# A change to a kernel

A Trainium2 kernel in Tile. Each change is traced through the code before it is run; then its result is given, and at the end why.

## The inputs

From the reference program:

~~~python
D_MODEL = 1024
BATCH = 1
SEQ = 512
DEPTH = 2
N_MIXERS = 2
N_POOL_LAYERS = (DEPTH + 1) // 2
N_ATTN_LAYERS = DEPTH // 2
POOL_WINDOWS = (2, 4, 8, 16)
N_POOL_GROUPS = len(POOL_WINDOWS)
POOL_GC = D_MODEL // N_POOL_GROUPS
HEAD_DIM = 64
N_HEADS = D_MODEL // HEAD_DIM
N_KV_HEADS = 4
N_GROUPS = N_HEADS // N_KV_HEADS
WINDOW = 128
BLOCK = 128
QKV_DIM = (N_HEADS + 2 * N_KV_HEADS) * HEAD_DIM
D_FF = 2816
CONV_W = 3
RMS_EPS = 1e-6
kernel_name = "hybrid_pool_swa_sink_alibi_convffn"
_drawn_inputs = setup_inputs
def setup_inputs(seed: int = 0) -> dict:
    key = jax.random.key(seed)
    ks = jax.random.split(key, 16)
    f32 = jnp.float32
    nrm = lambda k, shape, s: jax.random.normal(k, shape, f32) * s
    return {
        "x": nrm(ks[0], (BATCH, SEQ, D_MODEL), 1.0),
        "pool_w": nrm(ks[1], (N_POOL_LAYERS, N_POOL_GROUPS, POOL_GC, POOL_GC), POOL_GC ** -0.5),
        "pool_b": nrm(ks[2], (N_POOL_LAYERS, N_POOL_GROUPS, POOL_GC), 0.02),
        "pool_scale": 1.0 + nrm(ks[3], (N_POOL_LAYERS, D_MODEL), 0.05),
        "attn_w_qkv": nrm(ks[4], (N_ATTN_LAYERS, D_MODEL, QKV_DIM), D_MODEL ** -0.5),
        "attn_b_qkv": nrm(ks[5], (N_ATTN_LAYERS, QKV_DIM), 0.02),
        "attn_sinks": nrm(ks[6], (N_ATTN_LAYERS, N_HEADS), 0.5),
        "attn_w_o": nrm(ks[7], (N_ATTN_LAYERS, N_HEADS * HEAD_DIM, D_MODEL), (N_HEADS * HEAD_DIM) ** -0.5),
        "norm_mix": 1.0 + nrm(ks[8], (DEPTH, D_MODEL), 0.05),
        "norm_ffn": 1.0 + nrm(ks[9], (DEPTH, D_MODEL), 0.05),
        "ffn_w_in": nrm(ks[10], (DEPTH, D_MODEL, 2 * D_FF), D_MODEL ** -0.5),
        "ffn_conv_w": nrm(ks[11], (DEPTH, CONV_W, 2 * D_FF), CONV_W ** -0.5),
        "ffn_conv_b": nrm(ks[12], (DEPTH, 2 * D_FF), 0.02),
        "ffn_w_out": nrm(ks[13], (DEPTH, D_FF, D_MODEL), D_FF ** -0.5),
        "norm_f": 1.0 + nrm(ks[14], (D_MODEL,), 0.05),
    }
def setup_inputs(seed=0):
    import zlib
    import numpy as np
    out = dict(_drawn_inputs(seed))
    spreads = {}
    factors = {'pool_b': 2.841, 'attn_b_qkv': 4.116, 'attn_sinks': 3.635, 'ffn_conv_b': 3.384}
    for name, (base, spread) in spreads.items():
        noise = np.random.default_rng([zlib.crc32(name.encode()), seed]).standard_normal(out[name].shape)
        drawn = base * np.exp(spread * noise) if base else spread * noise
        out[name] = jnp.asarray(drawn.astype(out[name].dtype))
    for name, factor in factors.items():
        out[name] = (out[name] * factor).astype(out[name].dtype)
    return out
~~~

## The kernel

This version passes the check below. Lines that stand in the diff are not repeated here, as marked.

~~~python
from contextlib import ExitStack
import concourse.bass as bass
import concourse.tile as tile
from concourse import mybir
from concourse._compat import with_exitstack
from concourse.masks import make_identity
F32 = mybir.dt.float32
F32R = mybir.dt.float32r
I32 = mybir.dt.int32
AF = mybir.ActivationFunctionType
ALU = mybir.AluOpType
AX = mybir.AxisListType
P = 128
D = 1024
S = 512
NC = D // P
NT = S // P
WINDOWS = (2, 4, 8, 16)
BW = P + 16
FF = 2816
NF = FF // P
NFH = NF // 2
HD = 64
NH = 16
NKV = 4
EPS = 1e-6
MASKED = -1.0e32
V_PB = 0
V_PS = V_PB + NC
V_NM = V_PS + NC
V_NFF = V_NM + 2 * NC
V_NFIN = V_NFF + 2 * NC
V_BQKV = V_NFIN + NC
V_CW = V_BQKV + 12
V_CB = V_CW + 2 * 3 * 2 * NF
V_BV = V_CB + 2 * 2 * NF
# ... lines 37 to 52 stand in the diff
        T.matmul(ps, lhsT=wh, rhs=xl, start=False, stop=False, **kw)
        T.matmul(ps, lhsT=wl, rhs=xh, start=False, stop=stop, **kw)
    def weights(src, n, name):
        raw = wp.tile([P, 1024], F32, tag="raw", name=f"{name}_raw", bufs=3)
        nc.sync.dma_start(raw[:, :n], src)
        h = wp.tile([P, 1024], F32R, tag="wh", name=f"{name}_h")
        l = wp.tile([P, 1024], F32R, tag="wl", name=f"{name}_l")
        A.activation(h[:, :n], raw[:, :n], AF.Copy)
        V.tensor_tensor(l[:, :n], raw[:, :n], h[:, :n].bitcast(F32), ALU.subtract)
# ... lines 62 to 77 stand in the diff
    def col(i):
# ... lines 79 to 188 stand in the diff
        cw = [col(V_CW + (layer * 3 + t) * 2 * NF + m) for t in range(3)]
        t = fp.tile([P, S], F32, tag="t", name=f"{name}_t", bufs=4)
        A.activation(t, u, AF.Identity, bias=col(V_CB + layer * 2 * NF + m), scale=cw[2])
# ... lines 192 to 306 stand in the diff
            V.scalar_tensor_tensor(vv, ps, r[:, j : j + 1], vec[:, V_BV : V_BV + 256], ALU.mult, ALU.add)
            dh, dl = (t[:, j, : 8 * HD].rearrange("p (n z d) -> p n z d", n=4, z=2)[:, :, 1, :] for t in (vh, vl))
            v4 = vv.rearrange("p (n d) -> p n d", n=4)
            A.activation(dh, v4, AF.Copy)
# ... lines 311 to 391 stand in the diff
                mm3(ps, vw, px, i == 0, i == len(steps) - 1)
            p2 = ps.rearrange("p (a q) -> p a q", a=2)
# ... lines 394 to 426 stand in the diff
    from concourse.bass_utils import run_bass_kernel_spmd
    a = {k: np.asarray(v) for k, v in inputs.items()}
    def cols(v):
        v = v.reshape(-1, v.shape[-1] // P, P)
        return v.transpose(2, 0, 1).reshape(P, -1)
    b_qkv = a["attn_b_qkv"][0]
    vecs = np.concatenate(
        [
            cols(a["pool_b"].reshape(1, D)),
            cols(a["pool_scale"]),
            cols(a["norm_mix"]),
            cols(a["norm_ffn"]),
            cols(a["norm_f"].reshape(1, D)),
            cols(b_qkv.reshape(1, -1)),
            cols(a["ffn_conv_w"].reshape(6, 2 * FF)),
            cols(a["ffn_conv_b"]),
            np.broadcast_to(b_qkv[None, -256:], (P, 256)),
            np.broadcast_to(a["attn_sinks"], (P, NH)),
        ],
        axis=1,
    )
    def tiles(w, k, m):
        n = w.shape[1] // m
        return w.reshape(k, P, n, m).transpose(2, 1, 0, 3).reshape(n, P, k * m)
    x = a["x"][0]
    w_qkv = a["attn_w_qkv"][0]
    kq = tiles(w_qkv[:, :1280], NC, P)
    w_in = np.stack([tiles(w, NC, P).reshape(2, NF, P, D).transpose(1, 0, 2, 3) for w in a["ffn_w_in"]])
    w_out = np.stack([np.stack([tiles(w[i * FF // 2 : (i + 1) * FF // 2], NFH, P) for i in range(2)]) for w in a["ffn_w_out"]])
    arrays = {
        "x_tok": x,
        "x_t": x.reshape(S, NC, P).transpose(2, 1, 0),
        "vecs": vecs,
        "w_pool": a["pool_w"][0].reshape(4, 2, P, 256).transpose(2, 0, 1, 3).reshape(P, 2048),
        "w_kq": np.concatenate([kq[8:], kq[:8]]),
        "w_v": tiles(w_qkv[:, 1280:], NC, 256)[0],
        "w_o": tiles(a["attn_w_o"][0], NC, P),
        "w_in": w_in,
        "w_out": w_out,
    }
# ... lines 467 to 474 stand in the diff
~~~

## The check

Each version is built for the chip and then run in the instruction-level simulator with its race detector on. The run must end, and the outputs must be finite and agree with the reference within bounds. A version can fail by a data race, a semaphore race, a deadlock, NaN or inf, wrong values, a read of memory that it has not written, or a refusal by the build. The simulator fills memory that was never written with NaN and refuses most reads of bytes that still belong to an earlier tile. Tile gives a tile its slot at its first write; tiles of one tag take their slots in the order in which the code first writes them, while other ready work may be reordered; a deadlock over slots is found when the kernel is built. The race detector takes semaphore waits and drains, with what follows from them, as order. Queue order serves between TensorE's matmuls and transposes, except in the row-tile case below; on another engine it does not order a compute instruction's write after an earlier compute instruction's read, whatever the distance. It also counts as data races, when nothing orders them, two engines on one PSUM bank and 32-partition quadrant, reads included; two matmuls from different row tiles of one tiling mode into one bank and quadrant; and two Pool instructions in which different Q7 cores both read or both write the same 16 partitions, the cores being counted from each operand's start partition. A wait on an engine's compute instruction covers its earlier compute instructions. Most reads of SBUF or PSUM bytes last written under another tensor's name are refused, padding included.

## Change 1, to the kernel above

~~~diff
--- before.py
+++ after.py
@@ -37,16 +37,16 @@
 V_SINK = V_BV + 256
 NV = V_SINK + NH
 @with_exitstack
-def trunk(ctx: ExitStack, tc: tile.TileContext, x_tok, x_t, vecs, w_pool, w_kq, w_v, w_o, w_in, w_out, out):
+def trunk(ctx: ExitStack, tc: tile.TileContext, x_tok, x_t, vecs, w_pool, w_kq, w_v, w_o, w_in, w_out, out_a, out_b):
     nc = tc.nc
     V, A, G, T = nc.vector, nc.scalar, nc.gpsimd, nc.tensor
+    PSUM = bass.MemoryType.PSUM
     cst = ctx.enter_context(tc.tile_pool(name="cst", bufs=1))
     wp = ctx.enter_context(tc.tile_pool(name="wp", bufs=4))
     xp = ctx.enter_context(tc.tile_pool(name="xp", bufs=NC))
     sm = ctx.enter_context(tc.tile_pool(name="sm", bufs=2))
-    pp = ctx.enter_context(tc.tile_pool(name="pp", bufs=8, space=bass.MemoryType.PSUM))
-    def psum(name):
-        return pp.tile([P, S], F32, tag="ps", name=name)
+    def bank(pool, tag, n, name):
+        return pool.tile([P, S], F32, tag=tag, name=name, bufs=n)
     def mm3(ps, w, x, start, stop, **kw):
         (wh, wl), (xh, xl) = w, x
         T.matmul(ps, lhsT=wh, rhs=xh, start=start, stop=False, **kw)
@@ -62,16 +62,33 @@
         return h, l
     def part(w, k, m=P):
         return tuple(t[:, k * m : (k + 1) * m] for t in w)
+    def in_weights(layer, j, s):
+        return weights(w_in[layer, j, s], D, f"wi{layer}_{j}_{s}")
+    def out_weights(layer, half, m):
+        w = [
+            weights(w_out[layer, half, m, :, a * P : b * P], (b - a) * P, f"wo{layer}_{half}_{m}_{a}")
+            for a, b in ((0, 6), (6, NFH))
+        ]
+        return [part(w[k // 6], k % 6) for k in range(NFH)]
     first = tc.tile_pool(name="first", bufs=1)
     fst = first.__enter__()
     xt = fst.tile([P, NT, D], F32, name="xt")
     for i in range(NT):
         nc.sync.dma_start(xt[:, i, :], x_tok[i * P : (i + 1) * P, :])
     vec = cst.tile([P, NV], F32, name="vec")
-    nc.sync.dma_start(vec, vecs)
     wpool = []
-    for g in range(4):
-        wpool.append(weights(w_pool[:, g * 512 : (g + 1) * 512], 512, f"wpool{g}"))
+    for g in range(0, 4, 2):
+        raw = fst.tile([P, 1024], F32, name=f"wpool{g}_raw")
+        nc.sync.dma_start(raw, w_pool[:, g * 512 : (g + 2) * 512])
+        if g == 0:
+            nc.sync.dma_start(vec, vecs)
+        for i in range(2):
+            sl = slice(i * 512, (i + 1) * 512)
+            hh = fst.tile([P, 512], F32R, name=f"wpool{g + i}_h")
+            ll = fst.tile([P, 512], F32R, name=f"wpool{g + i}_l")
+            A.activation(hh, raw[:, sl], AF.Copy)
+            V.tensor_tensor(ll, raw[:, sl], hh.bitcast(F32), ALU.subtract)
+            wpool.append((hh, ll))
     h = [xp.tile([P, S], F32, tag="h", name=f"h{c}") for c in range(NC)]
     for c in range(NC):
         nc.sync.dma_start(h[c], x_t[:, c, :])
@@ -79,110 +96,111 @@
         return vec[:, i : i + 1]
     ident = cst.tile([P, P], F32, name="ident")
     make_identity(nc, ident)
+    rc = cst.tile([P, 16], F32, name="rc")
+    for t in range(15):
+        G.memset(rc[:, t : t + 1], 1.0 / (t + 1))
+    band = fst.tile([P, 8, BW], F32, name="band")
+    for g, w in enumerate(WINDOWS):
+        for b in (band[:, 4 + g, :], band[:, g, :]):
+            G.memset(b, 1.0 / w)
+            G.affine_select(b, b, [[1, BW]], ALU.is_ge, 0.0, base=0, channel_multiplier=-1)
+            G.affine_select(b, b, [[-1, BW]], ALU.is_ge, 0.0, base=w - 1, channel_multiplier=1)
+            G.affine_select(b, b, [[1, BW]], ALU.not_equal, 1.0 / w - 1.0, base=0, channel_multiplier=-1)
+        f = band[:, 4 + g, : w - 1]
+        G.affine_select(f, rc[:, : w - 1], [[1, w - 1]], ALU.is_ge, 0.0, base=0, channel_multiplier=-1)
+        G.tensor_tensor(f, f, ident[:, : w - 1], ALU.subtract)
     ones = cst.tile([P, P], F32, name="ones")
     G.memset(ones, 1.0)
-    rc = cst.tile([P, 16], F32, name="rc")
-    G.iota(rc, [[1, 16]], base=1, channel_multiplier=0, allow_small_or_imprecise_dtypes=True)
-    V.reciprocal(rc, rc)
-    rc1 = cst.tile([P, 16], F32, name="rc1")
-    V.tensor_scalar(rc1, rc, -1.0, None, ALU.add)
-    band = fst.tile([P, 8, BW], F32, name="band")
-    for g, w in enumerate(WINDOWS):
-        b = band[:, g, :]
-        G.memset(b, 1.0 / w)
-        G.affine_select(b, b, [[1, BW]], ALU.is_ge, 0.0, base=0, channel_multiplier=-1)
-        G.affine_select(b, b, [[-1, BW]], ALU.is_ge, 0.0, base=w - 1, channel_multiplier=1)
-        G.affine_select(b, b, [[1, BW]], ALU.not_equal, 1.0 / w - 1.0, base=0, channel_multiplier=-1)
-        f = band[:, 4 + g, :]
-        n = w - 1
-        dg = cst.tile([P, 16], F32, name=f"dg{g}")
-        G.affine_select(f[:, :n], rc[:, :n], [[1, n]], ALU.is_gt, 0.0, base=0, channel_multiplier=-1)
-        G.affine_select(dg[:, :n], rc1[:, :n], [[1, n]], ALU.is_equal, 0.0, base=0, channel_multiplier=-1)
-        V.tensor_tensor(f[:, :n], f[:, :n], dg[:, :n], ALU.add)
-        V.tensor_copy(f[:, n:], b[:, n:])
     def rsqrt_mean(dst, ssq, n):
-        v = sm.tile([P, NT], F32, tag="rs_v", name="rs_v")[:, :n]
+        def tmp(k, dt=F32):
+            return sm.tile([P, NT], dt, tag=f"rs_{k}", name=f"rs_{k}", bufs=4)[:, :n]
+        v = tmp("v")
         V.tensor_scalar(v, ssq, 1.0 / D, EPS, ALU.mult, ALU.add)
-        y = sm.tile([P, NT], F32, tag="rs_y", name="rs_y")[:, :n]
-        sh = sm.tile([P, NT], I32, tag="rs_i", name="rs_i")[:, :n]
+        sh = tmp("i", I32)
         V.tensor_scalar(sh, v.bitcast(I32), 1, None, ALU.logical_shift_right)
+        y = tmp("y")
         V.tensor_scalar(y.bitcast(I32), sh, -1.0, float(0x5F3759DF), ALU.mult, ALU.add)
-        t = sm.tile([P, NT], F32, tag="rs_t", name="rs_t")[:, :n]
-        for it in range(4):
-            V.tensor_tensor(t, y, y, ALU.mult)
-            V.tensor_tensor(t, t, v, ALU.mult)
-            V.tensor_scalar(t, t, -0.5, 1.5, ALU.mult, ALU.add)
-            V.tensor_tensor(dst if it == 3 else y, y, t, ALU.mult)
+        V.tensor_scalar(v, v, -0.5, None, ALU.mult)
+        t = tmp("t")
+        for it in range(3):
+            z = dst if it == 2 else y
+            if n == 1:
+                V.tensor_scalar(t, y, y, v, ALU.mult, ALU.mult)
+                V.tensor_scalar(z, t, 1.5, y, ALU.add, ALU.mult)
+            else:
+                V.tensor_tensor(t, y, y, ALU.mult)
+                V.tensor_tensor(t, t, v, ALU.mult)
+                V.scalar_tensor_tensor(z, t, 1.5, y, ALU.add, ALU.mult)
     class Norm:
         def __init__(self, name):
             self.name = name
             self.acc = None
+        def square(self, c, lo, hi):
+            sq = sm.tile([P, S], F32, tag="sq", name=f"{self.name}_sq{c}_{lo}")
+            A.activation(sq[:, lo:hi], h[c][:, lo:hi], AF.Square)
+            return sq
         def add(self, c, lo=0, hi=S):
             if self.acc is None:
                 self.acc = sm.tile([P, S], F32, tag="sqa", name=f"{self.name}_acc", bufs=1)
                 A.activation(self.acc[:, lo:hi], h[c][:, lo:hi], AF.Square)
                 return
-            sq = sm.tile([P, S], F32, tag="sq", name=f"{self.name}_sq{c}")
-            A.activation(sq[:, lo:hi], h[c][:, lo:hi], AF.Square)
-            V.tensor_tensor(self.acc[:, lo:hi], self.acc[:, lo:hi], sq[:, lo:hi], ALU.add)
-        def finish(self, tiles=range(NT)):
-            tiles = list(tiles)
+            sq = self.square(c, lo, hi)
+            G.tensor_tensor(self.acc[:, lo:hi], self.acc[:, lo:hi], sq[:, lo:hi], ALU.add)
+        def stats(self, ps, tiles=range(NT)):
             n = len(tiles)
-            ps = psum(f"{self.name}_ss")
             for i, j in enumerate(tiles):
                 T.matmul(ps[:, 2 * i : 2 * i + 2], lhsT=self.acc[:, j * P : (j + 1) * P], rhs=ones[:, :2], start=True, stop=True)
             r = sm.tile([P, NT], F32, tag="r", name=f"{self.name}_r")
             rsqrt_mean(r[:, :n], ps[:, : 2 * n].rearrange("p (a b) -> p a b", b=2)[:, :, 0], n)
-            pb = psum(f"{self.name}_pb")
+            return r
+        def spread(self, ps, r, tiles=range(NT)):
             for i, j in enumerate(tiles):
                 dg = sm.tile([P, P], F32, tag="rdiag", name=f"{self.name}_d{j}")
                 V.tensor_scalar(dg, ident, r[:, i : i + 1], None, ALU.mult)
-                T.matmul(pb[:, j * P : (j + 1) * P], lhsT=ones, rhs=dg, start=True, stop=True)
+                T.matmul(ps[:, j * P : (j + 1) * P], lhsT=ones, rhs=dg, start=True, stop=True)
             rb = sm.tile([P, S], F32, tag="rb", name=f"{self.name}_rb", bufs=1)
             lo, hi = tiles[0] * P, (tiles[-1] + 1) * P
-            V.tensor_copy(rb[:, lo:hi], pb[:, lo:hi])
-            return r, rb
+            A.activation(rb[:, lo:hi], ps[:, lo:hi], AF.Copy)
+            return rb
     def split_scaled(src, g, name):
         xh = xp.tile([P, S], F32R, tag="xh", name=f"{name}_h")
         xl = xp.tile([P, S], F32R, tag="xl", name=f"{name}_l")
         A.activation(xh, src, AF.Copy, scale=g)
         V.scalar_tensor_tensor(xl, src, g, xh.bitcast(F32), ALU.mult, ALU.subtract)
         return xh, xl
-    r0 = cst.tile([P, NT], F32, name="r0")
-    ss0 = cst.tile([P, NT], F32, name="ss0")
-    pool_ps = [psum(f"pool{c}") for c in range(NC)]
-    for i in range(NT):
-        junk = fst.tile([P, D], F32, tag="junk", name=f"junk{i}")
-        A.activation(junk, xt[:, i, :], AF.Square, accum_out=ss0[:, i : i + 1])
-        rsqrt_mean(r0[:, i : i + 1], ss0[:, i : i + 1], 1)
-        V.tensor_scalar(xt[:, i, :], xt[:, i, :], r0[:, i : i + 1], None, ALU.mult)
-        n = min(BW, S - i * P)
+    def pool_mixer(pp, norm, xs):
+        r0 = cst.tile([P, NT], F32, name="r0")
+        ss0 = cst.tile([P, NT], F32, name="ss0")
+        pool_ps = [bank(pp, *(("ps", 6) if c < 6 else ("aux", 2)), f"pool{c}") for c in range(NC)]
+        for i in range(NT):
+            junk = fst.tile([P, D], F32, tag="junk", name=f"junk{i}")
+            A.activation(junk, xt[:, i, :], AF.Square, accum_out=ss0[:, i : i + 1])
+            rsqrt_mean(r0[:, i : i + 1], ss0[:, i : i + 1], 1)
+            V.tensor_scalar(xt[:, i, :], xt[:, i, :], r0[:, i : i + 1], None, ALU.mult)
+            n = min(BW, S - i * P)
+            for c in range(NC):
+                T.matmul(
+                    pool_ps[c][:, i * P : i * P + n],
+                    lhsT=xt[:, i, c * P : (c + 1) * P],
+                    rhs=band[:, (0 if i else 4) + c // 2, :n],
+                    start=(i == 0),
+                    stop=(i == NT - 1),
+                    skip_group_check=True,
+                )
+        pool_x = [split_scaled(pool_ps[c], col(V_NM + c), f"px{c}") for c in range(NC)]
+        bs = cst.tile([P, NC], F32, name="bs")
+        V.tensor_tensor(bs, vec[:, V_PB : V_PB + NC], vec[:, V_PS : V_PS + NC], ALU.mult)
         for c in range(NC):
-            T.matmul(
-                pool_ps[c][:, i * P : i * P + n],
-                lhsT=xt[:, i, c * P : (c + 1) * P],
-                rhs=band[:, (0 if i else 4) + c // 2, :n],
-                start=(i == 0),
-                stop=(i == NT - 1),
-                skip_group_check=True,
-            )
-    pool_x = [split_scaled(pool_ps[c], col(V_NM + c), f"px{c}") for c in range(NC)]
-    bs = cst.tile([P, NC], F32, name="bs")
-    V.tensor_tensor(bs, vec[:, V_PB : V_PB + NC], vec[:, V_PS : V_PS + NC], ALU.mult)
-    for c in range(NC):
-        A.activation(h[c], h[c], AF.Identity, bias=bs[:, c : c + 1])
-    norm = Norm("n0")
-    xs = []
-    for c in range(NC):
-        g = c // 2
-        ps = psum(f"py{c}")
-        for k in range(2):
-            w = tuple(t[:, k * 256 + (c % 2) * P :][:, :P] for t in wpool[g])
-            mm3(ps, w, pool_x[2 * g + k], k == 0, k == 1)
-        V.scalar_tensor_tensor(h[c], ps, col(V_PS + c), h[c], ALU.mult, ALU.add)
-        xs.append(split_scaled(h[c], col(V_NFF + c), f"f0x{c}"))
-        norm.add(c)
-    first.__exit__(None, None, None)
+            A.activation(h[c], h[c], AF.Identity, bias=bs[:, c : c + 1])
+        for c in range(NC):
+            g = c // 2
+            ps = bank(pp, "ps", 6, f"py{c}")
+            for k in range(2):
+                w = tuple(t[:, k * 256 + (c % 2) * P :][:, :P] for t in wpool[g])
+                mm3(ps, w, pool_x[2 * g + k], k == 0, k == 1)
+            V.scalar_tensor_tensor(h[c], ps, col(V_PS + c), h[c], ALU.mult, ALU.add)
+            xs.append(split_scaled(h[c], col(V_NFF + c), f"f0x{c}"))
+            norm.add(c)
     def conv_chunk(fp, layer, ps, rb, m, name):
         u = fp.tile([P, S], F32, tag="u", name=f"{name}_u", bufs=3)
         V.tensor_tensor(u, ps, rb, ALU.mult)
@@ -192,115 +210,126 @@
         V.scalar_tensor_tensor(t[:, 1:], u[:, : S - 1], cw[1], t[:, 1:], ALU.mult, ALU.add)
         V.scalar_tensor_tensor(t[:, 2:], u[:, : S - 2], cw[0], t[:, 2:], ALU.mult, ALU.add)
         return t
-    def mlp(layer, xs, norm, after):
-        with tc.tile_pool(name=f"fp{layer}", bufs=2) as fp:
-            rb = None
-            for half in range(2):
-                z = []
-                todo = [(j, s) for j in range(half * NFH, (half + 1) * NFH) for s in (1, 0)]
-                groups = [todo[i : i + 4] for i in range(0, 4, 4)] + [[t] for t in todo[4:]]
-                conv = {}
-                for group in groups if half == 0 else [[t] for t in todo]:
-                    ws = [weights(w_in[layer, j, s], D, f"wi{layer}_{j}_{s}") for j, s in group]
-                    pss = [psum(f"u{layer}_{j}_{s}") for j, s in group]
-                    for k in range(NC):
-                        for w, ps in zip(ws, pss):
-                            mm3(ps, part(w, k), xs[k], k == 0, k == NC - 1)
-                    if rb is None:
-                        _, rb = norm.finish()
-                    for (j, s), ps in zip(group, pss):
-                        conv[j, s] = conv_chunk(fp, layer, ps, rb, s * NF + j, f"c{layer}_{j}_{s}")
-                        if s == 1:
-                            gt = conv[j, s]
-                            A.activation(gt, gt, AF.Silu)
-                            continue
-                        zz = fp.tile([P, S], F32, tag="zz", name=f"zz{layer}_{j}")
-                        V.tensor_tensor(zz, conv[j, 0], conv[j, 1], ALU.mult)
-                        zh = fp.tile([P, S], F32R, tag="zh", name=f"zh{layer}_{j}", bufs=NFH + 2)
-                        zl = fp.tile([P, S], F32R, tag="zl", name=f"zl{layer}_{j}", bufs=NFH + 2)
-                        A.activation(zh, zz, AF.Copy)
-                        V.tensor_tensor(zl, zz, zh.bitcast(F32), ALU.subtract)
-                        z.append((zh, zl))
-                if half == 0 or layer == 0:
-                    for m in range(NC):
-                        w = [
-                            weights(w_out[layer, half, m, :, a * P : b * P], (b - a) * P, f"wo{layer}_{half}_{m}_{a}")
-                            for a, b in ((0, 6), (6, 11))
-                        ]
-                        ps = psum(f"y{layer}_{half}_{m}")
-                        for k in range(NFH):
-                            mm3(ps, part(w[k // 6], k % 6), z[k], k == 0, k == NFH - 1)
-                        V.tensor_tensor(h[m], ps, h[m], ALU.add)
-                        if half == 1:
-                            after(fp, m, 0, S)
-                else:
-                    ws = {}
-                    for lo in (0, S // 2):
-                        hi = lo + S // 2
-                        for m in range(NC):
-                            w = [
-                                weights(w_out[layer, half, m, :, a * P : b * P], (b - a) * P, f"wo{layer}_{half}_{m}_{a}_{lo}")
-                                for a, b in ((0, 6), (6, 11))
-                            ]
-                            ps = psum(f"y{layer}_{half}_{m}_{lo}")[:, : hi - lo]
-                            for k in range(NFH):
-                                zz = tuple(t[:, lo:hi] for t in z[k])
-                                mm3(ps, part(w[k // 6], k % 6), zz, k == 0, k == NFH - 1)
-                            V.tensor_tensor(h[m][:, lo:hi], ps, h[m][:, lo:hi], ALU.add)
-                            after(fp, m, lo, hi)
-    norm1 = Norm("n1")
-    xs1 = []
-    def after0(fp, m, lo, hi):
+    def mlp_in(fp, pp, layer, half, xs, norm, rb):
+        todo = [(j, s) for j in range(half * NFH, (half + 1) * NFH) for s in (1, 0)]
+        groups = [[t] for t in todo] if rb is not None else [todo[:4]] + [[t] for t in todo[4:]]
+        z, conv, pend, r = [], {}, [], None
+        for group in groups:
+            ws = [in_weights(layer, j, s) for j, s in group]
+            pss = [bank(pp, "ps", 6, f"u{layer}_{j}_{s}") for j, s in group]
+            for k in range(NC):
+                for w, ps in zip(ws, pss):
+                    mm3(ps, part(w, k), xs[k], k == 0, k == NC - 1)
+            pend += zip(group, pss)
+            if rb is None:
+                if r is None:
+                    r = norm.stats(bank(pp, "aux", 2, f"{norm.name}_ss"))
+                    continue
+                rb = norm.spread(bank(pp, "aux", 2, f"{norm.name}_pb"), r)
+            for (j, s), ps in pend:
+                conv[s] = conv_chunk(fp, layer, ps, rb, s * NF + j, f"c{layer}_{j}_{s}")
+                if s == 1:
+                    A.activation(conv[1], conv[1], AF.Silu)
+                    continue
+                zz = fp.tile([P, S], F32, tag="zz", name=f"zz{layer}_{j}")
+                V.tensor_tensor(zz, conv[0], conv[1], ALU.mult)
+                zh = fp.tile([P, S], F32R, tag="zh", name=f"zh{layer}_{j}", bufs=NFH + 2)
+                zl = fp.tile([P, S], F32R, tag="zl", name=f"zl{layer}_{j}", bufs=NFH + 2)
+                A.activation(zh, zz, AF.Copy)
+                V.tensor_tensor(zl, zz, zh.bitcast(F32), ALU.subtract)
+                z.append((zh, zl))
+            pend = []
+        return z, rb
+    def mlp_out(pp, layer, half, z, after):
+        for m in range(NC):
+            w = out_weights(layer, half, m)
+            ps = bank(pp, "ps", 6, f"y{layer}_{half}_{m}")
+            for k in range(NFH):
+                mm3(ps, w[k], z[k], k == 0, k == NFH - 1)
+            V.tensor_tensor(h[m], ps, h[m], ALU.add)
+            if after is not None:
+                after(m)
+    norm0, norm1, norm2, norm3 = (Norm(f"n{i}") for i in range(4))
+    xs0, xs1, xs2 = [], [], []
+    def after0(m):
         xs1.append(split_scaled(h[m], col(V_NM + NC + m), f"ax{m}"))
         norm1.add(m)
-    mlp(0, xs, norm, after0)
-    norm2 = Norm("n2")
-    xs2 = []
-    with tc.tile_pool(name="ap", bufs=2) as ap:
+    with tc.tile_pool(name="pp0", bufs=6, space=PSUM) as pp:
+        pool_mixer(pp, norm0, xs0)
+        first.__exit__(None, None, None)
+        with tc.tile_pool(name="fp0", bufs=2) as fp:
+            z, rb = mlp_in(fp, pp, 0, 0, xs0, norm0, None)
+            mlp_out(pp, 0, 0, z, None)
+            z, rb = mlp_in(fp, pp, 0, 1, xs0, None, rb)
+            mlp_out(pp, 0, 1, z, after0)
+    with tc.tile_pool(name="ap", bufs=2) as ap, tc.tile_pool(name="pa", bufs=2, space=PSUM) as pa:
         dist = ap.tile([P, 2 * P], F32, name="dist", bufs=1)
         G.iota(dist, [[1, 2 * P]], base=-P, channel_multiplier=-1, allow_small_or_imprecise_dtypes=True)
         G.affine_select(dist, dist, [[-1, 2 * P]], ALU.is_ge, MASKED, base=P, channel_multiplier=1)
         G.affine_select(dist, dist, [[1, 2 * P]], ALU.is_gt, MASKED, base=0, channel_multiplier=-1)
-        def proj(i, name):
-            w = weights(w_kq[i], D, name)
-            ps = psum(f"{name}_ps")
-            return w, ps
-        group = [proj(i, f"kq{i}") for i in range(2)]
+        slopes = [2.0 ** (-8.0 / NH * (i + 1)) for i in range(NH)]
+        qs = ap.tile([P, NC], F32, name="qs", bufs=1)
+        for i in range(NH):
+            G.memset(qs[(i % 2) * HD : (i % 2 + 1) * HD, i // 2 : i // 2 + 1], HD**-0.5 / slopes[i])
+        bqs = ap.tile([P, NC], F32, name="bqs", bufs=1)
+        V.tensor_tensor(bqs, vec[:, V_BQKV : V_BQKV + 8], qs, ALU.mult)
+        vh = ap.tile([P, NT, 9 * HD], F32R, name="vh", bufs=1)
+        vl = ap.tile([P, NT, 9 * HD], F32R, name="vl", bufs=1)
+        for t in (vh, vl):
+            G.memset(t.bitcast(F32), 0.0)
+        def proj(i, ps, ks=range(NC), w=None):
+            w = w or weights(w_kq[i], D, f"kq{i}")
+            for k in ks:
+                mm3(ps, part(w, k), xs1[k], k == 0, k == NC - 1)
+            return w
+        kps = [bank(pa, "s", 3, f"kps{c}") for c in range(2)]
+        kw = [weights(w_kq[i], D, f"kq{i}") for i in range(2)]
         wv = [weights(w_v[:, a * 1024 : (a + 1) * 1024], 1024, f"wv{a}") for a in range(2)]
-        vps = [psum(f"vps{a}") for a in range(2)]
         for k in range(NC):
-            for w, ps in group:
-                mm3(ps, part(w, k), xs1[k], k == 0, k == NC - 1)
+            for c in range(2):
+                proj(c, kps[c], [k], kw[c])
+        vps = [bank(pa, "t", 2, f"vps{a}") for a in range(2)]
         for j in range(NT):
             for k in range(NC):
                 xk = tuple(t[:, j * P : (j + 1) * P] for t in xs1[k])
                 wk = part(wv[k // 4], k % 4, 256)
                 mm3(vps[j // 2][:, (j % 2) * 256 : (j % 2 + 1) * 256], xk, wk, k == 0, k == NC - 1)
-        r, rb = norm1.finish()
+        r = norm1.stats(bank(pa, "s", 3, "n1_ss"))
+        qps = bank(pa, "pj", 2, "q0")
+        proj(2, qps)
+        rb = norm1.spread(bank(pa, "av", 1, "n1_pb"), r)
         ku = []
         for c in range(2):
             u = ap.tile([P, S], F32, name=f"ku{c}", bufs=1)
-            V.tensor_tensor(u, group[c][1], rb, ALU.mult)
+            V.tensor_tensor(u, kps[c], rb, ALU.mult)
             V.tensor_scalar(u, u, col(V_BQKV + 8 + c), None, ALU.add)
             ku.append(u)
-        kz = [[ap.tile([P, S], F32R, name=f"kz{par}{t}", bufs=1) for t in range(2)] for par in range(2)]
-        for par in range(2):
-            for t in kz[par]:
-                G.memset(t[(1 - par) * HD : (2 - par) * HD].bitcast(F32), 0.0)
         def keys(n):
-            par = n % 2
-            src = slice(par * HD, (par + 1) * HD)
-            dst = slice((1 - par) * HD, (2 - par) * HD)
+            src = slice((n % 2) * HD, (n % 2 + 1) * HD)
+            dst = slice((1 - n % 2) * HD, (2 - n % 2) * HD)
             u = ku[n // 2]
-            kh, kl = kz[par]
+            kh = ap.tile([P, S], F32R, tag="kh", name=f"kh{n}")
+            kl = ap.tile([P, S], F32R, tag="kl", name=f"kl{n}")
             A.activation(kh[src], u[src], AF.Copy)
             V.tensor_tensor(kl[src], u[src], kh[src].bitcast(F32), ALU.subtract)
-            A.activation(kz[1 - par][0][dst], u[src], AF.Copy)
-            V.tensor_copy(kz[1 - par][1][dst], kl[src].bitcast(F32))
-        vh = ap.tile([P, NT, 9 * HD], F32R, name="vh", bufs=1)
-        vl = ap.tile([P, NT, 9 * HD], F32R, name="vl", bufs=1)
-        for t in (vh, vl):
-            G.memset(t.bitcast(F32), 0.0)
+            A.activation(kh[dst], u[src], AF.Copy)
+            V.tensor_copy(kl[dst], kl[src].bitcast(F32))
+            return kh, kl
+        def queries(c, ps):
+            u = ap.tile([P, S], F32, tag="qu", name=f"q{c}_u", bufs=1)
+            V.tensor_tensor(u, ps, rb, ALU.mult)
+            A.activation(u, u, AF.Identity, scale=qs[:, c : c + 1], bias=bqs[:, c : c + 1])
+            res = []
+            for par in range(2):
+                src = slice(par * HD, (par + 1) * HD)
+                dst = slice((1 - par) * HD, (2 - par) * HD)
+                t = ap.tile([P, S], F32R, tag="q", name=f"q{c}_{par}", bufs=8)
+                A.activation(t[src], u[src], AF.Copy)
+                V.tensor_tensor(t[dst], u[src], t[src].bitcast(F32), ALU.subtract)
+                res.append(t)
+            return res
+        key = {0: keys(0)}
+        q = {0: queries(0, qps)}
         for j in range(NT):
             ps = vps[j // 2][:, (j % 2) * 256 : (j % 2 + 1) * 256]
             vv = ap.tile([P, 256], F32, tag="vv", name=f"vv{j}", bufs=1)
@@ -311,81 +340,93 @@
             V.tensor_tensor(dl, v4, dh.bitcast(F32), ALU.subtract)
         oh = ap.tile([P, NC, S], F32R, name="oh", bufs=1)
         ol = ap.tile([P, NC, S], F32R, name="ol", bufs=1)
-        bq8 = ap.tile([P, 8], F32, name="bq8", bufs=1)
-        V.tensor_scalar(bq8, vec[:, V_BQKV : V_BQKV + 8], HD**-0.5, None, ALU.mult)
-        def queries(n):
-            res = []
-            for c in (2 * n, 2 * n + 1):
-                w, ps = proj(2 + c, f"q{c}")
-                for k in range(NC):
-                    mm3(ps, part(w, k), xs1[k], k == 0, k == NC - 1)
-                u = ap.tile([P, S], F32, tag="u", name=f"q{c}_u", bufs=1)
-                V.tensor_tensor(u, ps, rb, ALU.mult)
-                V.tensor_scalar(u, u, HD**-0.5, bq8[:, c : c + 1], ALU.mult, ALU.add)
-                qh = ap.tile([P, S], F32R, tag="qh", name=f"qh{c}", bufs=4)
-                ql = ap.tile([P, S], F32R, tag="ql", name=f"ql{c}", bufs=4)
-                A.activation(qh, u, AF.Copy)
-                V.tensor_tensor(ql, u, qh.bitcast(F32), ALU.subtract)
-                res.append((qh, ql))
-            return res
-        def attend(n, b, q):
-            nk = 1 if b == 0 else 2
-            k0 = P if b == 0 else 0
-            w = nk * P
+        wo_w, wo_ps = {}, {}
+        def fill_q(c):
+            st = {}
+            for k in range(NC):
+                if k == 0:
+                    st["ps"] = bank(pa, "pj", 2, f"q{c}")
+                    st["w"] = None
+                st["w"] = proj(2 + c, st["ps"], [k], st["w"])
+                if k == NC - 1:
+                    q[c] = queries(c, st["ps"])
+                yield
+        def wo_steps(m, ks):
+            for k in ks:
+                mm3(wo_ps[m], part(wo_w[m], k), (oh[:, k, :], ol[:, k, :]), k == 0, k == NC - 1)
+                yield
+        def fill_wo(m, tag):
+            wo_w[m] = weights(w_o[m], D, f"wo{m}")
+            wo_ps[m] = bank(pa, *tag, f"ao{m}")
+            yield from wo_steps(m, range(6))
+        def work():
+            for c in range(1, NC):
+                yield from fill_q(c)
+            for m in range(2):
+                yield from fill_wo(m, ("pj", 2))
+            for m in range(2, 5):
+                yield from fill_wo(m, ("s", 3))
+        todo = work()
+        done = [0]
+        def fill(upto):
+            while done[0] < upto and next(todo, 0) is None:
+                done[0] += 1
+        def scores(n, b):
+            w = P if b == 0 else 2 * P
             neg = ap.tile([P, 4], F32, tag="neg", name=f"neg{n}{b}", bufs=3)
             den = ap.tile([P, 4], F32, tag="den", name=f"den{n}{b}", bufs=3)
+            es = ap.tile([P, 4], F32, tag="es", name=f"es{n}{b}", bufs=3)
+            sink = vec[:, V_SINK + 4 * n : V_SINK + 4 * n + 4]
+            kk = max(b - 1, 0) * P
             sc = []
             for pr in range(2):
-                ps = psum(f"s{n}{b}{pr}")
-                st = ap.tile([P, 2, 2 * P], F32, tag="sc", name=f"sc{n}{b}{pr}", bufs=4)
+                ps = bank(pa, "s", 3, f"s{n}{b}{pr}")
+                st = ap.tile([P, 2, 2 * P], F32, tag="sc", name=f"sc{n}{b}{pr}", bufs=6)
                 for par in range(2):
-                    hd = 4 * n + 2 * pr + par
+                    i = 2 * pr + par
                     o = ps[:, par * 256 : par * 256 + 256]
-                    kh, kl = kz[par]
-                    kk = max(b - 1, 0) * P
-                    mm3(
-                        o,
-                        tuple(t[:, b * P : (b + 1) * P] for t in q[pr]),
-                        tuple(t[:, kk : kk + 256] for t in (kh, kl)),
-                        True,
-                        True,
+                    qt = q[2 * n + pr][par][:, b * P : (b + 1) * P]
+                    for x, kt in enumerate(key[n]):
+                        T.matmul(o, lhsT=qt, rhs=kt[:, kk : kk + 256], start=x == 0, stop=x == 1)
+                    V.tensor_tensor_reduce(
+                        out=st[:, par, :w],
+                        in0=o[:, :w],
+                        in1=dist[:, 2 * P - w :],
+                        scale=slopes[4 * n + i],
+                        scalar=sink[:, i : i + 1],
+                        op0=ALU.add,
+                        op1=ALU.max,
+                        accum_out=neg[:, i : i + 1],
                     )
-                    slope = 2.0 ** (-8.0 / NH * (hd + 1))
-                    V.scalar_tensor_tensor(st[:, par, :w], dist[:, k0 : k0 + w], slope, o[:, :w], ALU.mult, ALU.add)
-                V.tensor_reduce(neg[:, 2 * pr : 2 * pr + 2], st[:, :, :w], AX.X, ALU.max)
                 sc.append(st)
-            sink = vec[:, V_SINK + 4 * n : V_SINK + 4 * n + 4]
-            V.tensor_tensor(neg, neg, sink, ALU.max)
             V.tensor_scalar(neg, neg, -1.0, None, ALU.mult)
-            es = ap.tile([P, 4], F32, tag="es", name=f"es{n}{b}", bufs=3)
             V.tensor_tensor(es, neg, sink, ALU.add)
             A.activation(es, es, AF.Exp)
-            for pr in range(2):
-                for par in range(2):
-                    i = 2 * pr + par
-                    A.activation(sc[pr][:, par, :w], sc[pr][:, par, :w], AF.Exp, bias=neg[:, i : i + 1], accum_out=den[:, i : i + 1])
+            heads = [sc[i // 2][:, i % 2, :w] for i in range(4)]
+            for i, t in enumerate(heads):
+                A.activation(t, t, AF.Exp, bias=neg[:, i : i + 1], accum_out=den[:, i : i + 1])
             V.tensor_tensor(den, den, es, ALU.add)
             V.reciprocal(den, den)
-            for pr in range(2):
-                for par in range(2):
-                    i = 2 * pr + par
-                    V.tensor_scalar(sc[pr][:, par, :w], sc[pr][:, par, :w], den[:, i : i + 1], None, ALU.mult)
+            for i, t in enumerate(heads):
+                G.tensor_scalar(t, t, den[:, i : i + 1], 1.0, ALU.mult, ALU.mult)
+            return sc
+        def transposed(n, b, sc):
             pt = []
-            for kb in range(nk):
-                ps = psum(f"t{n}{b}{kb}")
-                for pr in range(2):
-                    for par in range(2):
-                        i = 2 * pr + par
-                        T.transpose(ps[:, i * P : (i + 1) * P], sc[pr][:, par, kb * P : (kb + 1) * P], ident)
+            for kb in range(1 if b == 0 else 2):
+                ps = bank(pa, "t", 2, f"t{n}{b}{kb}")
+                for i in range(4):
+                    T.transpose(ps[:, i * P : (i + 1) * P], sc[i // 2][:, i % 2, kb * P : (kb + 1) * P], ident)
                 th = ap.tile([P, S], F32R, tag="th", name=f"th{n}{b}{kb}")
                 tl = ap.tile([P, S], F32R, tag="tl", name=f"tl{n}{b}{kb}")
                 A.activation(th, ps, AF.Copy)
                 V.tensor_tensor(tl, ps, th.bitcast(F32), ALU.subtract)
                 pt.append((th, tl))
-            ps = psum(f"o{n}{b}")[:, : 2 * P]
-            steps = [(kb, par) for kb in range(nk) for par in range(2)]
+            return pt
+        def weighted(n, b, pt):
+            ps = bank(pa, "av", 1, f"o{n}{b}")[:, : 2 * P]
+            steps = [(kb, par) for kb in range(len(pt)) for par in range(2)]
             for i, (kb, par) in enumerate(steps):
-                j = b - nk + 1 + kb
+                j = b - len(pt) + 1 + kb
                 c0 = (2 * n + 1) * HD - par * HD
                 vw = tuple(t[:, j, c0 : c0 + P] for t in (vh, vl))
                 px = tuple(t.rearrange("p (a z q) -> p a z q", a=2, z=2)[:, :, par, :] for t in pt[kb])
@@ -394,33 +435,104 @@
             dh, dl = (t[:, 2 * n : 2 * n + 2, b * P : (b + 1) * P] for t in (oh, ol))
             A.activation(dh, p2, AF.Copy)
             V.tensor_tensor(dl, p2, dh.bitcast(F32), ALU.subtract)
-        q = queries(0)
-        for n in range(NKV):
-            nxt = queries(n + 1) if n + 1 < NKV else None
-            keys(n)
-            for b in range(NT):
-                attend(n, b, q)
-            q = nxt
+        fill(2 * NC)
+        units = [(n, b) for n in range(NKV) for b in range(NT)]
+        sc, pt = {}, {}
+        NU = len(units)
+        for i in range(NU + 3):
+            base = 2 * NC + i * 4
+            if i < NU:
+                n, b = units[i]
+                if b == 0:
+                    fill((2 * n + 2) * NC)
+                sc[i] = scores(n, b)
+                if b == 2 and n + 1 < NKV:
+                    key[n + 1] = keys(n + 1)
+            fill(base + 1)
+            if 0 <= i - 3 < NU:
+                weighted(*units[i - 3], pt.pop(i - 3))
+            fill(base + 2)
+            if 0 <= i - 2 < NU:
+                pt[i - 2] = transposed(*units[i - 2], sc.pop(i - 2))
+            fill(base + 4)
+        fill(1000)
         for m in range(NC):
-            w = weights(w_o[m], D, f"wo{m}")
-            ps = psum(f"ao{m}")
-            for k in range(NC):
-                mm3(ps, part(w, k), (oh[:, k, :], ol[:, k, :]), k == 0, k == NC - 1)
-            V.tensor_tensor(h[m], ps, h[m], ALU.add)
+            if m in wo_w:
+                for _ in wo_steps(m, range(6, NC)):
+                    pass
+            else:
+                for _ in fill_wo(m, ("t", 2)):
+                    pass
+                for _ in wo_steps(m, range(6, NC)):
+                    pass
+            V.tensor_tensor(h[m], wo_ps[m], h[m], ALU.add)
             xs2.append(split_scaled(h[m], col(V_NFF + NC + m), f"f1x{m}"))
             norm2.add(m)
-    norms = {0: Norm("n3"), S // 2: Norm("n4")}
-    def after1(fp, m, lo, hi):
-        nm = norms[lo]
-        nm.add(m, lo, hi)
-        if m < NC - 1:
-            return
-        _, rb = nm.finish(range(lo // P, hi // P))
-        for c in range(NC):
-            o = fp.tile([P, S // 2], F32, tag="o", name=f"o{c}_{lo}", bufs=4)
-            V.scalar_tensor_tensor(o, h[c][:, lo:hi], col(V_NFIN + c), rb[:, lo:hi], ALU.mult, ALU.mult)
-            nc.sync.dma_start(out[c, :, lo:hi], o)
-    mlp(1, xs2, norm2, after1)
+    HS = S // 2
+    with tc.tile_pool(name="fp1", bufs=2) as fp:
+        with tc.tile_pool(name="pp1", bufs=6, space=PSUM) as pp:
+            z, rb = mlp_in(fp, pp, 1, 0, xs2, norm2, None)
+            mlp_out(pp, 1, 0, z, None)
+            z, rb = mlp_in(fp, pp, 1, 1, xs2, None, rb)
+        with tc.tile_pool(name="pt", bufs=2, space=PSUM) as pp:
+            tok = [[bank(pp, "tok", 4, f"tok{j}_{a}") for a in range(2)] for j in range(2)]
+            hg = [fp.tile([P, S], F32, tag="hg", name=f"hg{m}", bufs=NC) for m in range(NC)]
+            def chunk(m, w, lo, hi):
+                ps = bank(pp, "y", 2, f"y1_1_{m}_{lo}")[:, lo:hi]
+                for k in range(NFH):
+                    mm3(ps, w[k], tuple(t[:, lo:hi] for t in z[k]), k == 0, k == NFH - 1)
+                V.tensor_tensor(h[m][:, lo:hi], ps, h[m][:, lo:hi], ALU.add)
+                G.tensor_scalar(hg[m][:, lo:hi], h[m][:, lo:hi], col(V_NFIN + m), 1.0, ALU.mult, ALU.mult)
+            def turn(m):
+                for j in range(2):
+                    o = tok[j][m // 4][:, (m % 4) * P : (m % 4 + 1) * P]
+                    T.transpose(o, hg[m][:, HS + j * P : HS + (j + 1) * P], ident)
+            NB = NC - 2
+            for m in range(NB):
+                chunk(m, out_weights(1, 1, m), 0, S)
+                norm3.add(m)
+                if m:
+                    turn(m - 1)
+            w = {m: out_weights(1, 1, m) for m in range(NB, NC)}
+            for m in range(NB, NC):
+                chunk(m, w[m], 0, HS)
+                norm3.add(m, 0, HS)
+                if m == NB:
+                    turn(NB - 1)
+            chunk(NB, w[NB], HS, S)
+            norm3.add(NB, HS, S)
+            ra = norm3.stats(bank(pp, "aux", 2, "n3a_ss"), range(2))
+            chunk(NB + 1, w[NB + 1], HS, S)
+            sq = norm3.square(NB + 1, HS, S)
+            rb = norm3.spread(bank(pp, "aux", 2, "n3a_pb"), ra, range(2))
+            for c in range(NC):
+                o = fp.tile([P, HS], F32, tag="o", name=f"o{c}", bufs=4)
+                G.tensor_tensor(o, hg[c][:, :HS], rb[:, :HS], ALU.mult)
+                nc.sync.dma_start(out_a[c], o)
+            turn(NB)
+            ps = bank(pp, "aux", 2, "n3b_ss")
+            for x, t in enumerate((norm3.acc, sq)):
+                for j in range(2):
+                    T.matmul(
+                        ps[:, 2 * j : 2 * j + 2],
+                        lhsT=t[:, HS + j * P : HS + (j + 1) * P],
+                        rhs=ones[:, :2],
+                        start=x == 0,
+                        stop=x == 1,
+                        skip_group_check=True,
+                    )
+            turn(NB + 1)
+            r = sm.tile([P, NT], F32, tag="r", name="n3b_r")
+            for j in range(2):
+                rsqrt_mean(r[:, j : j + 1], ps[:, 2 * j : 2 * j + 1], 1)
+            for j in range(2):
+                for a in range(2):
+                    o = fp.tile([P, S], F32, tag="u", name=f"ob{j}{a}", bufs=3) if a else fp.tile([P, S], F32, tag="t", name=f"ob{j}{a}", bufs=4)
+                    if a:
+                        A.activation(o, tok[j][a], AF.Copy, scale=r[:, j : j + 1])
+                    else:
+                        V.tensor_scalar(o, tok[j][a], r[:, j : j + 1], None, ALU.mult)
+                    nc.sync.dma_start(out_b[j * P : (j + 1) * P, a * S : (a + 1) * S], o)
 def kernel(**inputs):
     import numpy as np
     import concourse.bacc as bacc
@@ -467,8 +579,10 @@
     arrays = {k: np.ascontiguousarray(v) for k, v in arrays.items()}
     nc = bacc.Bacc("TRN2", target_bir_lowering=False, num_devices=1)
     args = [nc.dram_tensor(k, v.shape, mybir.dt.from_np(v.dtype), kind="ExternalInput").ap() for k, v in arrays.items()]
-    out = nc.dram_tensor("out", (NC, P, S), F32, kind="ExternalOutput").ap()
+    out_a = nc.dram_tensor("out_a", (NC, P, S // 2), F32, kind="ExternalOutput").ap()
+    out_b = nc.dram_tensor("out_b", (S // 2, D), F32, kind="ExternalOutput").ap()
     with tile.TileContext(nc) as tc:
-        trunk(tc, *args, out)
+        trunk(tc, *args, out_a, out_b)
     r = run_bass_kernel_spmd(nc, [arrays], core_ids=[0])
-    return np.asarray(r.results[0]["out"]).reshape(D, S).T.reshape(1, S, D)
+    a, b = (np.asarray(r.results[0][k]) for k in ("out_a", "out_b"))
+    return np.concatenate([a.reshape(D, S // 2).T, b], axis=0).reshape(1, S, D)
~~~

### Trace

1. The diff, in order.
   - Signature and PSUM: outputs become `out_a`, `out_b`; `bank()` replaces `psum()`, with per-tag counts.
   - Pool weights go into `fst`, and `vec` is loaded between the two raw loads.
   - `band`/`rc` are built on Pool.
   - `rsqrt_mean` has three iterations; `Norm` is split into `square`/`stats`/`spread`.
   - `pool_mixer`, `mlp_in` and `mlp_out` become functions.
   - Attention: `qs`, `bqs`, packed query halves, `kh`/`kl` tags, and a generator `work()` that feeds projection and `w_o` matmuls between units.
   - Last layer: pools `fp1`, `pp1`, `pt`; transposed token output; `n3b_ss` sums two tensors.

2. Band. For `w = 16`, `f = band[:, 4 + g, :15]`. `affine_select` keeps `rc[j]` where j - p >= 0, else 0; subtracting `ident` gives 1/(j+1) - 1 on the diagonal. `rc` columns 0 to 14 are all written by `memset`, and 15 are read at most. The values equal those of the removed `dg` sum.

3. PSUM bank counts. `pp0`: ps 6 + aux 2 = 8. `pa`: s 3 + t 2 + pj 2 + av 1 = 8. `pp1`: 6 + 2. `pt`: tok 4 + y 2 + aux 2 = 8. Each tile is 2 KiB, one bank, so all four pools fit exactly.

4. `rsqrt_mean`. `v` becomes -0.5v, `t = y*y*v`, `z = (t + 1.5)*y`: a Newton step. A start error near 3e-2 shrinks to about 2e-3, 5e-6, then rounding, so three trips suffice. Scalars `y` and `v` are both fp32 [P, 1], which the Trainium skill's VectorE page permits.

5. `mlp_in`. The first group holds 4 banks and hits `continue`; the next takes a fifth, then `spread` runs and `pend` drains five. Tag "ps" has 6, aux holds ss and pb, and four weight pairs fit `wp` bufs=4. No slot cycle appears there. `zh`/`zl` have 13 slots; the third tile of half 1 waits for half 0's `z[0]`, freed by `mlp_out`, which is written earlier.

6. SBUF in attention, bytes per partition. `ap`: dist 1024, vh/vl 18432, ku 4096, kh/kl 8192, qu 2048, q 16384, vv 1024, oh/ol 32768, sc 12288, th/tl 8192, small 208: total 104656. `wp` 45056, `xp` 49152, `sm` 9504, `cst` 3920. The sum is 212288, against about 208 KiB = 212992 by the Trainium skill's SBUF page. It fits by some 500 bytes; rounding small tiles to 32 bytes adds under 500. Tight, but no refusal follows.

7. Query slots. `q` has 8 buffers, two per c. c=4 completes at step 32, reached in `fill(base + 4)` of i=3, after `scores(0, 3)`, the last reader of q[0]. c=6 completes at 48, i=7, after `scores(1, 3)`. Closed by that order.

8. Does the generator reach `w_o` matmuls only after their `oh` rows exist? `for c in range(1, NC): yield from fill_q(c)` is 7 × 8 = 56 yields. Step 57 is `wo_steps(0, ...)` at k=0, step 58 k=1, step 59 k=2, step 60 k=3, step 61 k=4. Each runs `mm3(wo_ps[m], part(wo_w[m], k), (oh[:, k, :], ol[:, k, :]), ...)`, reading all 512 columns of row k.

9. Writers of `oh`: `weighted` writes `t[:, 2 * n : 2 * n + 2, b * P : (b + 1) * P]`. Row 4 belongs to n=2, units 8 to 11. `weighted(*units[i - 3], ...)` emits these at i = 11, 12, 13, 14.

10. Pacing by hand, `base = 2 * NC + i * 4`.
    - Start: `fill(16)`. i=0: base 16, done ends at 20. i=9: base 52, done ends at 56.
    - i=10: base 56. `fill(57)` does k=0, then `weighted(unit 7)`, `fill(58)` does k=1, `fill(60)` does k=2 and 3. Rows 2 and 3 belong to n=1, units 4 to 7, all now written.
    - i=11: base 60. `fill(61)` runs before the `weighted` of that trip and does k=4. No unit of n=2 has passed `weighted` yet; unit 8 comes on the next line, units 9 to 11 three trips later.
    So `oh[:, 4, :]` and `ol[:, 4, :]` are read with none of their 512 columns written.

11. Can anything hold that read back? `oh` has one buffer, and there is no earlier memset of it, unlike `vh`/`vl`. A dependency is tracked from accesses already traced, so the later writes can only wait for the read, not precede it. The `fill((2 * n + 2) * NC)` at n=3 asks for 64 at i=12, again past 56, confirming that the count runs into `w_o` early. The bytes of `oh` row 4 are either never written or hold data of tiles from the earlier `fst`/`fp0` pools; either way it is an illegal read.

12. Remaining place: `n3b_ss`. Order: x=0 j=0 `start`, x=0 j=1 `start`, then x=1 j=0 and j=1 without. The Trainium skill's PSUM page says a first matmul clears the written-bits of the whole 2 KiB bank on its quadrants. The start of j=1 therefore clears columns 0 and 1, and x=1 j=0 overwrites instead of adding. The sum of `norm3.acc` is lost for token tile 2, so its `r` is too large by about sqrt(8). `skip_group_check=True` silences the group check. This is a second certain fault, finite in kind, in the tail.

13. Other tail items: `out_weights` for the last two m use four `wp` pairs, equal to its 4 buffers; `tok` banks receive `turn` for all eight m before they are read. `hg` is written by Pool in SBUF, legal.

14. Weighing: two faults hold on every schedule. The premature read of `oh` row 4 lies in attention, well before the `n3b_ss` overwrite, so it is met first. The forecast is a read of memory not yet written, with wrong values behind it.

Verdict before the run: it reads memory that it has not written, or goes out of bounds (chance of passing: 3 in 100).

### Result

The version read memory that it had not written, or went out of bounds.

~~~text
RuntimeError: Attempt to read data for sbuf tensor oh_3415 (id: 550) accessed memory that's potentially conflicting with
  - zl0_18_2421 (line 237, id: 397)
  - zl0_19_2502 (line 237, id: 410)
~~~

## Trying a fix

Steps 8 to 11 found it: `oh_3415` (id 550) is read in row 4 over bytes of `zl0_18_2421` and `zl0_19_2502` (line 237 is theirs). A repair must hold row k until its writes precede it. Step 12's `n3b_ss` start is mended too.

~~~diff
--- before.py
+++ after.py
@@ -369,6 +369,7 @@
         todo = work()
         done = [0]
+        cap = [7 * NC]
         def fill(upto):
-            while done[0] < upto and next(todo, 0) is None:
+            while done[0] < min(upto, cap[0]) and next(todo, 0) is None:
                 done[0] += 1
         def scores(n, b):
@@ -452,4 +453,5 @@
             if 0 <= i - 3 < NU:
                 weighted(*units[i - 3], pt.pop(i - 3))
+                cap[0] = 1000 if i - 3 >= 3 * NT - 1 else 7 * NC + (i - 2) // NT * 2
             fill(base + 2)
             if 0 <= i - 2 < NU:
@@ -518,5 +520,5 @@
                         lhsT=t[:, HS + j * P : HS + (j + 1) * P],
                         rhs=ones[:, :2],
-                        start=x == 0,
+                        start=x == 0 and j == 0,
                         stop=x == 1,
                         skip_group_check=True,
~~~

The cap stays at 60 until `weighted` of unit 11 at i=14, then `fill(74)` catches up, so rows 4 and 5 are written first; all 56 query steps still fit. From there the slot order equals that of the version that built. One start in `n3b_ss` keeps the first sums. The risk is a further fault in the tail, which has not run, or a slot deadlock from the moved matmuls. A pass is likelier than not. Chance of passing: 82 in 100.

The patched version passed the check.

The run confirms that the three hunks together pass in the simulator; the patched version was not run on a chip. The start in `n3b_ss` was not tested alone. The patch cures the early read and gives up the filling on trips 11 to 13, where m=1's rows 0 to 3 could run. "The cap stays at 60 until" unit 11 is inexact: it is 56 first, 58 from i=6 and 60 from i=10.

## Why change 1 failed

The deciding rule, that most reads of bytes last written under another tensor's name are refused, comes from the message and the check. Before the change, `w_o` projections followed the whole attention loop, so every row of `oh` was written first. The message names the tensor only; that row 4 is the first read refused is likely. A chip would be harmed too: the code issues the matmul before its operand exists, so stale values would enter `ao0`.

The trace in hindsight. The forecast before the run was right. Step 10 decided it, with steps 8 and 9. One phrase of step 10 is false: "units 9 to 11 three trips later". They are weighted on trips 12, 13 and 14, one to three trips later, as step 9 lists.

The result settles step 11's open choice of earlier owner: the `fp0` pool. It also settles the tight space sum of step 6, since the simulator was reached.

Step 12's second fault is sound by the Trainium skill's PSUM page: the second `start` clears the first group's bits, and the square sums of seven of eight channel tiles are lost for token tile 2. The patched version lacks it, through `start=x == 0 and j == 0`. Its wrong values were not seen in a run, because the first fault came before them.

To carry over. When work is moved into a generator paced by a step count, count the step that first reads each row of a shared buffer and compare it with the trip that writes that row's last part.
